# A change to a kernel

A Trainium2 kernel in Tile for eight cores. Each change is traced through the code before it is run; then its result is given, and at the end why.

## The inputs

From the reference program:

~~~python
D_MODEL = 1024
BATCH = 1
SEQ = 1024
DEPTH = 2
CTX_LEN = 256
GRID_W = 64
ROPE_BASE = 10000.0
NORM_EPS = 1e-6
NEG_INF = -1e30
A_HEADS = 8
A_KV_HEADS = 2
A_HEAD_DIM = 64
A_WIDTH = A_HEADS * A_HEAD_DIM
A_KV_WIDTH = A_KV_HEADS * A_HEAD_DIM
WINDOW = 128
A_BLOCK = 128
B_GROUPS = 8
B_WIDTH = D_MODEL // 2
B_GROUP_DIM = B_WIDTH // B_GROUPS
CHUNK = 128
EVEN_MIX = A_WIDTH + B_WIDTH
EVEN_SPLITS = [A_WIDTH, A_WIDTH + A_KV_WIDTH, A_WIDTH + 2 * A_KV_WIDTH,
               A_WIDTH + 2 * A_KV_WIDTH + B_WIDTH, A_WIDTH + 2 * A_KV_WIDTH + 2 * B_WIDTH]
EVEN_IN = A_WIDTH + 2 * A_KV_WIDTH + 2 * B_WIDTH + EVEN_MIX
C_HEADS = 16
C_NOPE = 64
C_ROPE = 32
C_V = 64
Q_RANK = 256
KV_RANK = 128
C_WIDTH = C_HEADS * C_V
ODD_SPLITS = [Q_RANK, Q_RANK + KV_RANK, Q_RANK + KV_RANK + C_ROPE]
ODD_IN = Q_RANK + KV_RANK + C_ROPE + C_WIDTH
Q_BLOCK = 128
N_EVEN = (DEPTH + 1) // 2
N_ODD = DEPTH // 2
kernel_name = 'hybrid_dit_window_gmlp_mla'
_drawn_inputs = setup_float32
def setup_float32(seed: int = 0) -> dict:
    key = jax.random.key(0)
    ks = jax.random.split(key, 24)
    f32 = jnp.float32
    def nrm(k, shape, s=1.0):
        return jax.random.normal(k, shape, f32) * s
    def w(k, shape, fan_in, g=1.0):
        return nrm(k, shape, g * fan_in ** -0.5)
    def gain(k, shape):
        return 1.0 + nrm(k, shape, 0.05)
    return {
        'x': nrm(ks[0], (BATCH, SEQ, D_MODEL)),
        'c': nrm(ks[1], (BATCH, D_MODEL)),
        'ctx': nrm(ks[2], (BATCH, CTX_LEN, D_MODEL)),
        'c_ctx': nrm(ks[3], (D_MODEL,)),
        'norm_g': gain(ks[4], (DEPTH, D_MODEL)),
        'w_ada': w(ks[5], (DEPTH, D_MODEL, 3 * D_MODEL), D_MODEL, 0.5),
        'b_ada': nrm(ks[6], (DEPTH, 3 * D_MODEL), 0.02),
        'w_in0': w(ks[7], (N_EVEN, D_MODEL, EVEN_IN), D_MODEL),
        'sink0': nrm(ks[8], (N_EVEN, A_HEADS), 0.5),
        'gm_ln_g': gain(ks[9], (N_EVEN, B_WIDTH)),
        'gm_ln_b': nrm(ks[10], (N_EVEN, B_WIDTH), 0.02),
        'gm_ws': w(ks[11], (N_EVEN, B_GROUPS, CHUNK, CHUNK), CHUNK),
        'gm_bs': 1.0 + nrm(ks[12], (N_EVEN, B_GROUPS, CHUNK), 0.02),
        'w_out0': w(ks[13], (N_EVEN, EVEN_MIX, D_MODEL), EVEN_MIX),
        'w_in1': w(ks[14], (N_ODD, D_MODEL, ODD_IN), D_MODEL),
        'q_norm': gain(ks[15], (N_ODD, Q_RANK)),
        'w_qb': w(ks[16], (N_ODD, Q_RANK, C_HEADS * (C_NOPE + C_ROPE)), Q_RANK),
        'kv_norm': gain(ks[17], (N_ODD, KV_RANK)),
        'w_kvb': w(ks[18], (N_ODD, KV_RANK, C_HEADS * (C_NOPE + C_V)), KV_RANK),
        'w_out1': w(ks[19], (N_ODD, C_WIDTH, D_MODEL), C_WIDTH),
        'final_g': gain(ks[20], (D_MODEL,)),
    }
def setup_float32(seed=0):
    import zlib
    import numpy as np
    out = dict(_drawn_inputs(seed))
    spreads = {}
    factors = {'ctx': 6.076,
     'norm_g': 4.853,
     'b_ada': 4.366,
     'sink0': 8.0,
     'gm_ln_g': 8.0,
     'gm_ln_b': 8.0,
     'gm_bs': 8.0,
     'q_norm': 8.0,
     'w_qb': 3.225,
     'kv_norm': 8.0}
    for name, (base, spread) in spreads.items():
        noise = np.random.default_rng([zlib.crc32(name.encode()), seed]).standard_normal(out[name].shape)
        drawn = base * np.exp(spread * noise) if base else spread * noise
        out[name] = __import__('jax').numpy.asarray(drawn.astype(out[name].dtype))
    for name, factor in factors.items():
        out[name] = (out[name] * factor).astype(out[name].dtype)
    return out
def setup_inputs():
    return {k: jnp.asarray(v).astype(jnp.bfloat16) for k, v in setup_float32(0).items()}
~~~

## The kernel

This version passes the check below. Parts that the changes do not touch are left out, as marked.

~~~python
from contextlib import ExitStack
import numpy as np
import ml_dtypes
from concourse import mybir
import concourse.bass as bass
F32, F16, BF = mybir.dt.float32, mybir.dt.float16, mybir.dt.bfloat16
ACTF = mybir.ActivationFunctionType
ALU = mybir.AluOpType
AX = mybir.AxisListType
G8 = [list(range(8))]
ALL = ("core_a", "core_b", "hbm")
EPS = 1e-6
NP, PR = 4, 32
BASE = set("cb tid_s sel zw tmk_s wo0 w1 wqb wkvb cs1 tkp_s half eps_t ones_b cbT cond xT cat x1 th thc wada1 M0 M1 A0 m0 m1".split())
def input_shard_spec():
    return {
        "x": (None, ALL, None),
        "ctx": (None, ALL, None),
        "w_ada": (None, None, ALL),
        "b_ada": (None, ALL),
        "w_qb": (None, None, ALL),
        "w_kvb": (None, None, ALL),
    }
def _rope_tables(pos_row, pos_col, d):
    half = d // 2
    inv = 10000.0 ** (-np.arange(half // 2, dtype=np.float32) / (half // 2))
    ar = pos_row[:, None].astype(np.float32) * inv[None]
    ac = pos_col[:, None].astype(np.float32) * inv[None]
    ang = np.concatenate([ar, ar, ac, ac], 1)
    return np.cos(ang).T, np.sin(ang).T
def _rot(d):
    half = d // 2
    q = half // 2
    r = np.zeros((d, d), np.float32)
    for b in (0, half):
        for j in range(q):
            r[b + q + j, b + j] = -1.0
            r[b + j, b + q + j] = 1.0
    return r
def _tables():
    n = 1024
    row, col = np.arange(n) // 64, np.arange(n) % 64
# ... lines 43 to 53 left out
    sel = np.zeros((128, 2, 96), np.float16)
# ... lines 55 to 79 left out
def kernel(tc, ins, outs):
    nc = tc.nc
    V, S, P, T, D = nc.vector, nc.scalar, nc.gpsimd, nc.tensor, nc.sync
    mm = T.matmul
# ... lines 84 to 86 left out
    with tc.sbuf_pool(name="sb", bufs=1) as sb, ExitStack() as es_late, ExitStack() as es_early:
        cur = [es_early.enter_context(tc.sbuf_pool(name="ea", bufs=1))]
        wk = es_early.enter_context(tc.sbuf_pool(name="wke", bufs=2))
        es_ps = ExitStack()
        ps = es_ps.enter_context(tc.psum_pool(name="ps", bufs=3))
        def t1(shape, dt, name):
            return (sb if name in BASE else cur[0]).tile(shape, dt, name=name)
        def pt(tag, shape=(128, 512), dt=F32):
            return ps.tile(list(shape), dt, name="p_" + tag, tag=tag, bufs={"s": 3, "st": 3, "o": 2}[tag])
        with tc.manual_schedule(engines={mybir.EngineType.SP}):
# ... lines 97 to 151 left out
            W = ins["w_out0"][0]
# ... lines 153 to 167 left out
        def after(insts, dep, why):
            for i in insts:
                tc.add_manual_dep(i.ins, dep.ins.name, mybir.DependencyInfo(mybir.DependencyClass.Sync, mybir.DependencyReason.DATA), reason=why)
        def order(b, a):
            tc.add_manual_dep(b.ins, a.ins.name, mybir.DependencyInfo(mybir.DependencyClass.NoSync, mybir.DependencyReason.DATA), reason="order")
# ... lines 173 to 190 left out
        zw = t1([128, 512], BF, "zw")
        P.memset(zw[:], 0.0)
        def warm(tile, n, rhs):
            for _ in range(n):
                mm(tile, zw[:, 0:128], rhs, start=True, stop=True)
# ... lines 196 to 204 left out
        V.scalar_tensor_tensor(out=cond[:], in0=th[:], scalar=1.0, in1=cbT[:, 0:16], op0=ALU.add, op1=ALU.mult)
        M = [t1([128, 8, 6], F32, f"M{l}") for l in range(2)]
        def ada(l):
            pm = pt("o", (128, 6))
            for j in range(3):
                for k in range(8):
                    mm(pm[:, 2 * j : 2 * j + 2], wada[l][:, k, 128 * j : 128 * j + 128], cond[:, k : 16 : 8], start=(k == 0), stop=(k == 7))
            m = t1([128, 6], F32, f"m{l}")
            bias = cbT[:, 16 + 3 * l : 19 + 3 * l].unsqueeze(2).to_broadcast([128, 3, 2])
            V.scalar_tensor_tensor(out=m[:].rearrange("p (j s) -> p j s", s=2), in0=pm[:].rearrange("p (j s) -> p j s", s=2), scalar=0.5, in1=bias, op0=ALU.mult, op1=ALU.add)
            return m
        def gather(pairs):
            with tc.collective(replica_groups=G8, shared_outs=[o for o, _ in pairs], sems=len(pairs)) as cc:
                incs = [cc.remote_dma_broadcast_einops(o, i, remote_sem=cc.sems[n], repeat="R p f -> S p R f") for n, (o, i) in enumerate(pairs)]
                trig = cc.last_trigger
                for n, (o, _) in enumerate(pairs):
                    cc.wait_inc(cc.sems[n], incs[n], acquire=[o])
            return trig
        def ada_cols(l):
            mv = M[l][:].rearrange("p r (j s) -> p (r j) s", s=2)
            A = t1([128, 8, 2], F32, f"A{l}")
            for s in range(2):
                V.scalar_tensor_tensor(out=A[:, :, s], in0=mv[:, 8:16, s], scalar=1.0, in1=cbT[:, 22 + 8 * l : 30 + 8 * l], op0=ALU.add, op1=ALU.mult)
            return A, mv[:, 0:8, :], mv[:, 16:24, :]
# ... lines 229 to 233 left out
        for i, (t, r) in enumerate(((xt, 128), (xo, 32))):
            scr = wk.tile([128, 1024], BF, name="scr")
# ... lines 236 to 238 left out
            xn = wk.tile([128, 1024], F16, name="xn")
# ... lines 240 to 256 left out
        V.tensor_tensor(out=hT[:, :, 128:160], in0=hT[:, :, 128:160], in1=A0[:, :, 1:2].to_broadcast([128, 8, 32]), op=ALU.mult)
        V.tensor_tensor(out=hT[:, :, 128:160], in0=hT[:, :, 128:160], in1=B0[:, :, 1:2].to_broadcast([128, 8, 32]), op=ALU.add)
# ... lines 259 to 279 left out
        V.tensor_tensor(out=kt1[:], in0=kraw[:], in1=cs0[:, 0:128], op=ALU.mult)
        V.tensor_tensor(out=kt2[:], in0=pkr[:], in1=cs0[:, 128:256], op=ALU.mult)
        V.tensor_tensor(out=kvx[:, 0, 0:128], in0=kt1[:], in1=kt2[:], op=ALU.add)
# ... lines 283 to 311 left out
        V.tensor_tensor(out=qt1[:], in0=qs[:, :, 0:128], in1=cs0[:, 0:128].unsqueeze(1).to_broadcast([128, 4, 128]), op=ALU.mult)
        V.tensor_tensor(out=qt2[:], in0=pqr[:], in1=cs0[:, 128:256].unsqueeze(1).to_broadcast([128, 4, 128]), op=ALU.mult)
# ... lines 314 to 322 left out
        V.tensor_reduce(out=mxc[:], in_=psc[:], axis=AX.X, op=ALU.max)
        for g in range(2):
# ... lines 325 to 332 left out
            V.tensor_reduce(out=mxs[:, 4 * g : 4 * g + 4, 1], in_=pb[:], axis=AX.X, op=ALU.max)
        pvt = pt("st", (128, 4, 128), F16)
        pvo = pt("st", (128, 128), F16)
        for j in range(4):
            T.transpose(pvt[:, j, :], vsel[:, j, :], ident)
        T.transpose(pvo[:], kvx[:, 1, 0:128], ident)
        S.copy(vx[:, 0:2, :, 0:64], pvt[:, 0:2].rearrange("p b (g c) -> p b g c", g=2))
        S.copy(vx[:, 2, :, 0:64], pvo[:].rearrange("p (g c) -> p g c", g=2))
        S.copy(vx[:, 3:5, :, 0:64], pvt[:, 2:4].rearrange("p b (g c) -> p b g c", g=2))
        mx8 = t1([128, 8], F32, "mx8")
        V.tensor_tensor(out=mx8[:], in0=mxs[:, :, 0], in1=mxs[:, :, 1], op=ALU.max)
        V.tensor_tensor(out=mx8[:], in0=mx8[:], in1=sinkB[:], op=ALU.max)
        V.tensor_tensor(out=mxc[:], in0=mxc[:], in1=sinkC[:], op=ALU.max)
# ... lines 346 to 348 left out
        es = t1([128, 10], F32, "es")
        V.tensor_tensor(out=es[:, 0:8], in0=sinkB[:], in1=nm[:, 0:8], op=ALU.add)
        V.tensor_tensor(out=es[:, 8:10], in0=sinkC[:], in1=nm[:, 8:10], op=ALU.add)
        gv = [t1([128, 512], F16, f"gv{j}") for j in range(2)]
        vvc = t1([128, 4, 32], F16, "vvc")
        vvc_all = t1([128, 8, 4, 32], F16, "vvc_all")
        pvc = pt("o", (128, 4, 32))
        for j in range(4):
            for k in range(8):
                mm(pvc[:, j, :], wvv[:, k, 128 * j : 128 * j + 128], hT[:, k, 128:160], start=(k == 0), stop=(k == 7))
        act(vvc[:], pvc[:], ACTF.Gelu)
        m1 = ada(1)
        trigv = gather([(vvc_all[:].rearrange("p r a f -> p r (a f)"), vvc[:].rearrange("p a f -> p (a f)")), (M[1][:], m1[:])])
        after(held_d, trigv, "exchange goes first")
        for g in range(2):
            row = 64 if g == 0 else 0
            pm_ = pt("s")
            for i in range(4):
                mm(pm_[:, 128 * i : 128 * i + 128], nm[:, 4 * g + i : 4 * g + i + 1].to_broadcast([128, 128]), ident, start=True, stop=True)
            S.copy(qA[g][row : row + 1, :, 0:128], pm_[row : row + 1, :].rearrange("p (i q) -> p i q", i=4))
            pc_ = pt("o", (128, 128))
            mm(pc_[:], nm[:, 8 + g : 9 + g].to_broadcast([128, 128]), ident, start=True, stop=True)
            V.tensor_copy(qC[g][row : row + 1, :, :], pc_[row : row + 1, :].rearrange("p (i q) -> p i q", i=4))
        pvv = pt("st")
        for k in range(8):
            mm(pvv[:], hT[:, k, 0:128], wvv[:, k, :], start=(k == 0), stop=(k == 7))
        act(gv[0][:], pvv[:], ACTF.Gelu)
        ug = t1([128, 4, 160], F16, "ug")
        for i0 in (0, 2):
            pu = pt("st", (128, 2, 160))
            for i in range(2):
                for k in range(8):
                    mm(pu[:, i, :], wu[:, k, 128 * (i0 + i) : 128 * (i0 + i) + 128], hT[:, k, :], start=(k == 0), stop=(k == 7))
            lastg = act(ug[:, i0 : i0 + 2, :], pu[:], ACTF.Gelu)
        bst = t1([128, 2, 6], F32, "bst")
        bmv = t1([128, 2, 2], F32, "bmv")
        brs = t1([128, 2], F32, "brs")
        def vnorm(j, src):
            V.bn_stats(out=bst[:, j, :], in_=src)
            V.bn_aggr(out=bmv[:, j, :], in_=bst[:, j, :])
            V.tensor_scalar_add(brs[:, j : j + 1], bmv[:, j, 1:2], EPS)
            P.tensor_tensor(out=brs[:, j : j + 1], in0=brs[:, j : j + 1], in1=half[:, 0:1], op=ALU.pow)
            V.tensor_scalar(out=gv[j][:], in0=src, scalar1=bmv[:, j, 0:1], scalar2=brs[:, j : j + 1], op0=ALU.subtract, op1=ALU.mult)
            V.tensor_tensor(out=gv[j][:], in0=gv[j][:], in1=lnG[:], op=ALU.mult)
            V.tensor_tensor(out=gv[j][:], in0=gv[j][:], in1=lnB[:], op=ALU.add)
        pw = pt("o", (128, 8, 128), BF)
        for g in range(8):
# ... lines 396 to 402 left out
        V.tensor_copy(wsT2[:], pw2[:])
        order(act(es[:], es[:], ACTF.Exp), lastg)
        cat = t1([128, 8, 160], F16, "cat")
        aR = t1([128, 8, 64], F16, "aR")
# ... lines 407 to 409 left out
        for g in range(2):
            pl = []
            for kb in range(5):
                p_ = pt("st")
                mm(p_[:], kA[g][:, 128 * kb : 128 * kb + 128], qA[g][:, :, 0:128], start=True, stop=(kb >= 2))
                if kb < 2:
                    mm(p_[:], identb, tmk_s[:, 256 + 128 * kb : 384 + 128 * kb].unsqueeze(1).to_broadcast([128, 4, 128]), start=False, stop=True)
                e_ = wk.tile([128, 512], F16, name="pe0", bufs=10)
                act(e_[:], p_[:], ACTF.Exp)
                pl.append(e_)
            pc = pt("st", (128, 2, 128))
            for kb in range(2):
                mm(pc[:, kb, :], kA[g][:, 384 + 128 * kb : 512 + 128 * kb], qC[g][:, :, :], start=True, stop=True)
            ec = wk.tile([128, 2, 128], F16, name="pe0c")
            act(ec[:], pc[:], ACTF.Exp)
            po = pt("o", (128, 4, 65))
            for i in range(4):
                for kb in range(5):
                    mm(po[:, i, :], pl[kb][:, 128 * i : 128 * i + 128], vx[:, kb, g, :], start=(kb == 0), stop=(kb == 4))
            V.tensor_tensor(out=den[:, 4 * g : 4 * g + 4], in0=po[:, :, 64], in1=es[:, 4 * g : 4 * g + 4], op=ALU.add)
            V.reciprocal(rin[:, 4 * g : 4 * g + 4], den[:, 4 * g : 4 * g + 4])
            V.tensor_tensor(out=aR[:, 4 * g : 4 * g + 4, :], in0=po[:, :, 0:64], in1=rin[:, 4 * g : 4 * g + 4].unsqueeze(2).to_broadcast([128, 4, 64]), op=ALU.mult)
            poc = pt("o", (128, 65))
            for kb in range(2):
                mm(poc[:], ec[:, kb, :], vx[:, 3 + kb, g, :], start=(kb == 0), stop=(kb == 1))
            V.tensor_tensor(out=den[:, 8 + g : 9 + g], in0=poc[:, 64:65], in1=es[:, 8 + g : 9 + g], op=ALU.add)
            V.reciprocal(rin[:, 8 + g : 9 + g], den[:, 8 + g : 9 + g])
            for d in range(2):
# ... lines 438 to 441 left out
        pat = t1([128, 4, 128], F16, "pat")
        S.copy(pat[:], patp[:])
        pacp = pt("s", (128, 4, 2, 32), F16)
        for g in range(2):
            T.transpose(pacp[:, 2 * g : 2 * g + 2].rearrange("p m d q -> p (m d q)"), acR[:, g].rearrange("p d c -> p (d c)"), ident)
        pac = t1([128, 4, 2, 32], F16, "pac")
        S.copy(pac[:], pacp[:])
        vvs = t1([128, 4, 4, 32], F16, "vvs")
        V.tensor_copy(vvs[:], vvc_all[:, bass.ds((pidv // 4) * 4, 4), :, :].rearrange("p r a f -> p a r f"))
# ... lines 451 to 456 left out
        for i0 in range(0, 8, 2):
            pg = pt("st", (128, 2, 160))
            for i in range(2):
                ch = i0 + i
                for k in range(8):
                    mm(pg[:, i, :], wg[:, k, 128 * ch : 128 * ch + 128], hT[:, k, :], start=(k == 0), stop=(k == 7))
            tg = wk.tile([128, 2, 160], F16, name="tg")
            tgl = act(tg[:], pg[:], ACTF.Tanh, scale=0.5)
            V.scalar_tensor_tensor(out=sg[:, i0 : i0 + 2, :], in0=tg[:], scalar=1.0, in1=pg[:], op0=ALU.add, op1=ALU.mult)
            if i0 >= 4:
                V.tensor_tensor(out=ug[:, i0 - 4 : i0 - 2, :], in0=ug[:, i0 - 4 : i0 - 2, :], in1=sg[:, i0 : i0 + 2, :], op=ALU.mult)
        for j in range(4):
            pz = pt("s", (128, 320))
            mm(pz[:, 0:256], gv[0][:, 128 * j : 128 * j + 128], wsT[:, 2 * j : 2 * j + 2, :], start=True, stop=False)
            mm(pz[:, 0:256], c128[:], bsB[:, 2 * j : 2 * j + 2, :], start=False, stop=True)
            mm(pz[:, 256:320], gv[1][:, 128 * j : 128 * j + 128], wsT2[:, 2 * j : 2 * j + 2, :], start=True, stop=False)
            mm(pz[:, 256:320], c128[:], bsC[:, 2 * j : 2 * j + 2, :], start=False, stop=True)
            for e in range(2):
                r = slice(64 * e, 64 * e + 64)
                V.scalar_tensor_tensor(out=cat[r, 4 + j, 0:128], in0=pz[r, 128 * e : 128 * e + 128], scalar=1.0 / 32, in1=ug[r, j, 0:128], op0=ALU.mult, op1=ALU.mult)
                V.scalar_tensor_tensor(out=cat[r, 4 + j, 128:160], in0=pz[r, 256 + 32 * e : 288 + 32 * e], scalar=1.0 / 32, in1=ug[r, j, 128:160], op0=ALU.mult, op1=ALU.mult)
        V.scalar_tensor_tensor(out=cat[:, 0:4, 0:128], in0=pat[:], scalar=1.0 / 32, in1=sg[:, 0:4, 0:128], op0=ALU.mult, op1=ALU.mult)
        for d in range(2):
            r = slice(64 * d, 64 * d + 64)
            V.scalar_tensor_tensor(out=cat[r, 0:4, 128:160], in0=pac[r, :, d, :], scalar=1.0 / 32, in1=sg[r, 0:4, 128:160], op0=ALU.mult, op1=ALU.mult)
        es_early.close()
        cur[0] = es_late.enter_context(tc.sbuf_pool(name="la", bufs=1, reuse_waits="tile"))
        wk = es_late.enter_context(tc.sbuf_pool(name="wkl", bufs=2, reuse_waits="tile"))
        wo1 = t1([128, 8, 1024], BF, "wo1")
        fgC = t1([128, 256], BF, "fgC")
        late = [
            D.dma_start(out=wo1[:], in_=ins["w_out1"][0].rearrange("(k p) n -> p k n", p=128)),
        ] + [
            D.dma_start(out=fgC[32 * n : 32 * n + 32, :], in_=ins["final_g"][256 * n : 256 * n + 256].partition_broadcast(32))
            for n in range(4)
        ]
        A1, B1, G1 = ada_cols(1)
        g1h = t1([128, 8], F16, "g1h")
        V.tensor_copy(g1h[:], G1[:, :, 0])
        gB = t1([128, 1024], F16, "gB")
        for n0 in (0, 4):
            pgb = pt("o")
            for n in range(4):
                mm(pgb[:, 128 * n : 128 * n + 128], g1h[:, n0 + n : n0 + n + 1].to_broadcast([128, 128]), ident, start=True, stop=True)
            S.copy(gB[:, 128 * n0 : 128 * n0 + 512], pgb[:])
        pre = S.preload_act_table_set("natural_log_exp_and_others")
        order(pre, tgl)
        g16 = t1([128, 8, 2], F32, "g16")
        V.tensor_scalar_mul(g16[:], G0, 16.0)
        x1 = t1([128, 8, 160], F16, "x1")
        pss = pt("o", (128, 160))
        for n in range(8):
            py = pt("st", (128, 160))
            for k in range(8):
                kk = (k + 4) % 8
                mm(py[:], wo0[:, kk, 128 * n : 128 * n + 128], cat[:, kk, :], start=(k == 0), stop=(k == 7))
            V.scalar_tensor_tensor(out=x1[:, n, 0:128], in0=py[:, 0:128], scalar=g16[:, n, 0:1], in1=xT[:, n, 0:128], op0=ALU.mult, op1=ALU.add)
            V.scalar_tensor_tensor(out=x1[:, n, 128:160], in0=py[:, 128:160], scalar=g16[:, n, 1:2], in1=xT[:, n, 128:160], op0=ALU.mult, op1=ALU.add)
            sq = wk.tile([128, 160], BF, name="sq")
            act(sq[:], x1[:, n, :], ACTF.Square)
            mm(pss[:], ones_b[:], sq[:], start=(n == 0), stop=(n == 7))
        rs1 = t1([128, 160], F32, "rs1")
        act(rs1[:], pss[:], ACTF.Ln, scale=1.0 / 1024, bias=eps_t[:])
        act(rs1[:], rs1[:], ACTF.Exp, scale=-0.5)
        h1 = t1([128, 8, 160], F16, "h1")
        for n in range(8):
            (P if n in (2, 5) else V).tensor_tensor(out=h1[:, n, :], in0=x1[:, n, :], in1=rs1[:], op=ALU.mult)
            V.tensor_scalar(out=h1[:, n, 128:160], in0=h1[:, n, 128:160], scalar1=A1[:, n, 1:2], scalar2=B1[:, n, 1:2], op0=ALU.mult, op1=ALU.add)
            if n % 2:
                V.tensor_scalar(out=h1[:, n, 0:128], in0=h1[:, n, 0:128], scalar1=A1[:, n, 0:1], scalar2=B1[:, n, 0:1], op0=ALU.mult, op1=ALU.add)
            else:
                act(h1[:, n, 0:128], h1[:, n, 0:128], ACTF.Identity, scale=A1[:, n, 0:1], bias=B1[:, n, 0:1])
        wkp = t1([128, 8, 128], BF, "wkp")
        P.memset(wkp[:, :, 0:64], 0.0)
        P.tensor_copy(wkp[:, :, 64:96], w1[:, :, 384:416])
        wr = wkp[:, :, 96:128].rearrange("p k (b s j) -> p k b s j", b=2, s=2)
        wsr = w1[:, :, 384:416].rearrange("p k (b s j) -> p k b s j", b=2, s=2)
        for b in range(2):
            P.tensor_copy(wr[:, :, b, 1, :], wsr[:, :, b, 0, :])
            P.tensor_scalar(out=wr[:, :, b, 0, :], in0=wsr[:, :, b, 1, :], scalar1=-1.0, scalar2=None, op0=ALU.mult)
        KT = [t1([97, 8, 160], F16, f"KT{h}") for h in range(2)]
        QT = [t1([97, 1024], F16, f"QT{h}") for h in range(2)]
        wqn = t1([128, 2, 2, 96], BF, "wqn")
        P.memset(wqn[:], 0.0)
        wqs = wqb[:].rearrange("p j (h c) -> p j h c", h=2)
        wpe = t1([128, 2, 2, 2, 32], BF, "wpe")
        for h in range(2):
            P.tensor_copy(wqn[:, :, h, 0:64], wqs[:, :, h, 0:64])
            src = wqs[:, :, h, 64:96]
            P.tensor_copy(wpe[:, :, 0, h, :], src)
            dst = wpe[:, :, 1, h, :].rearrange("p j (b s i) -> p j b s i", b=2, s=2)
            srs = src.rearrange("p j (b s i) -> p j b s i", b=2, s=2)
            for b in range(2):
                P.tensor_copy(dst[:, :, b, 1, :], srs[:, :, b, 0, :])
                P.tensor_scalar(out=dst[:, :, b, 0, :], in0=srs[:, :, b, 1, :], scalar1=-1.0, scalar2=None, op0=ALU.mult)
        wk2 = t1([128, 128], BF, "wk2")
        for h in range(2):
            P.tensor_copy(wk2[:, 64 * h : 64 * h + 64], wkvb[:, 128 * h : 128 * h + 64])
        cbq = t1([128, 2], F32, "cbq")
        P.tensor_scalar(out=cbq[:], in0=cbT[:, 38:40], scalar1=float(96.0 ** -0.5), scalar2=None, op0=ALU.mult)
        for h in range(2):
            P.memset(KT[h][96:97], 1.0)
        kvn = t1([128, 160], F16, "kvn")
        kvn_all = t1([128, 8, 160], F16, "kvn_all")
        kpe = t1([128, 160], F16, "kpe")
        qan = t1([128, 2, 128], F16, "qan")
        qan_all = t1([128, 8, 2, 128], F16, "qan_all")
        pkv = pt("st", (128, 160))
        for k in range(8):
            mm(pkv[:], w1[:, k, 256:384], h1[:, k, :], start=(k == 0), stop=(k == 7))
        pkp = pt("st", (128, 160))
        for k in range(8):
            mm(pkp[:], wkp[:, k, :], h1[:, k, :], start=(k == 0), stop=(k == 7))
        sqk = t1([128, 160], BF, "sqk")
        act(sqk[:], pkv[:], ACTF.Square)
        psk = pt("o", (128, 160))
        mm(psk[:], ones_b[:], sqk[:], start=True, stop=True)
        rk = t1([128, 160], F32, "rk")
        act(rk[:], psk[:], ACTF.Ln, scale=1.0 / 128, bias=eps_t[:])
        act(rk[:], rk[:], ACTF.Exp, scale=-0.5)
        V.scalar_tensor_tensor(out=kvn[:], in0=pkv[:], scalar=cbT[:, 40:41], in1=rk[:], op0=ALU.mult, op1=ALU.mult)
        kp1 = t1([128, 128], F16, "kp1")
        kp2 = t1([128, 128], F16, "kp2")
        V.tensor_tensor(out=kp1[64:96, :], in0=pkp[64:96, 0:128], in1=tkp_s[64:96, :], op=ALU.mult)
        V.tensor_tensor(out=kp2[64:96, :], in0=pkp[96:128, 0:128], in1=tkp_s[96:128, :], op=ALU.mult)
        V.tensor_tensor(out=kpe[64:96, 0:128], in0=kp1[64:96, :], in1=kp2[64:96, :], op=ALU.add)
        S.copy(kpe[64:96, 128:160], pkp[64:96, 128:160])
        pqa = pt("st", (128, 2, 128))
        for j in range(2):
            for k in range(8):
                mm(pqa[:, j, :], w1[:, k, 128 * j : 128 * j + 128], h1[:, k, 0:128], start=(k == 0), stop=(k == 7))
        sqq = t1([128, 2, 128], BF, "sqq")
        act(sqq[:], pqa[:], ACTF.Square)
        psq = pt("o", (128, 128))
        for j in range(2):
            mm(psq[:], ones_b[:], sqq[:, j, :], start=(j == 0), stop=(j == 1))
        rq = t1([128, 128], F32, "rq")
        act(rq[:], psq[:], ACTF.Ln, scale=1.0 / 256, bias=eps_t[:])
        act(rq[:], rq[:], ACTF.Exp, scale=-0.5)
        for j in range(2):
            V.scalar_tensor_tensor(out=qan[:, j, :], in0=pqa[:, j, :], scalar=cbq[:, j : j + 1], in1=rq[:], op0=ALU.mult, op1=ALU.mult)
        with tc.collective(replica_groups=G8, shared_outs=[kvn_all[:], KT[0][:], KT[1][:], qan_all[:]], sems=2) as cc:
            inc = cc.remote_dma_broadcast_einops(kvn_all[:], kvn[:], remote_sem=cc.sems[0], repeat="R p f -> S p R f")
            for h in range(2):
                inc += cc.remote_dma_broadcast_einops(KT[h][64:96], kpe[64:96, :], remote_sem=cc.sems[0], repeat="R p f -> S p R f")
            inc2 = cc.remote_dma_broadcast_einops(qan_all[:], qan[:], remote_sem=cc.sems[1], repeat="R p a f -> S p R a f")
            trig2 = cc.last_trigger
            cc.wait_inc(cc.sems[0], inc, acquire=[kvn_all[:], KT[0][64:96], KT[1][64:96]])
            cc.wait_inc(cc.sems[1], inc2, acquire=[qan_all[:]])
        sg1 = t1([128, 8, 128], F16, "sg1")
        for i0 in range(0, 8, 4):
            pg = pt("s", (128, 4, 128))
            for i in range(4):
                for k in range(8):
                    mm(pg[:, i, :], w1[:, k, 416 + 128 * (i0 + i) : 544 + 128 * (i0 + i)], h1[:, k, 0:128], start=(k == 0), stop=(k == 7))
            tg = wk.tile([128, 4, 128], F16, name="tg1")
            act(tg[:], pg[:], ACTF.Tanh, scale=0.5)
            V.scalar_tensor_tensor(out=sg1[:, i0 : i0 + 4, :], in0=tg[:], scalar=1.0, in1=pg[:], op0=ALU.add, op1=ALU.mult)
        w1g = t1([128, 8, 1024], F16, "w1g")
        for k in range(8):
            for n in (0, 512):
                P.tensor_tensor(out=w1g[:, k, n : n + 512], in0=wo1[:, k, n : n + 512], in1=gB[:, n : n + 512], op=ALU.mult)
        es_ps.close()
        ps2 = es_late.enter_context(tc.psum_pool(name="ps2", bufs=2, reuse_waits="tile"))
        def p2(tag, shape, dt=F32):
            return ps2.tile(list(shape), dt, name="p2_" + tag, tag=tag, bufs={"s": 2, "st": 2, "o": 2}[tag])
        kf = kvn_all[:].rearrange("p r f -> p (r f)")
        KTf = [KT[h][:].rearrange("p r f -> p (r f)") for h in range(2)]
        v1 = t1([128, 10, 2, 65], F16, "v1")
        P.memset(v1[:, :, :, 64:65], 1.0)
        wv = wkvb[:].rearrange("p (h s c) -> p h s c", h=2, s=2)[:, :, 1, :]
        kps = []
        def kprep():
            for a, n, tag in ((0, 1024, "s"), (1024, 256, "st")):
                pk = p2(tag, (128, n))
                for b in range(0, n, 512):
                    w_ = min(512, n - b)
                    mm(pk[:, b : b + w_], wk2[:], kf[:, a + b : a + b + w_], start=True, stop=True)
                kps.append((a, n, pk))
            V.tensor_copy(KTf[0][0:64, 0:512], kps[0][2][0:64, 0:512])
            S.copy(KTf[0][0:64, 512:1024], kps[0][2][0:64, 512:1024])
            V.tensor_copy(KTf[0][0:64, 1024:1280], kps[1][2][0:64, :])
        def kprep2():
            S.copy(KTf[1][0:64, 1024:1280], kps[1][2][64:128, :])
            S.copy(KTf[1][0:64, 0:1024], kps[0][2][64:128, :])
        def vprep():
            for b0, nb in ((0, 4), (4, 4), (8, 2)):
                pv = p2("st", (128, nb, 128))
                for b in range(nb):
                    kb = b0 + b
                    mm(pv[:, b, :], kf[:, 128 * kb : 128 * kb + 128], wv, start=True, stop=True)
                S.copy(v1[:, b0 : b0 + nb, :, 0:64], pv[:].rearrange("p b (h c) -> p b h c", h=2))
        def qprep(t):
            cols = slice(256 * t, 256 * t + 256)
            qv = [qan_all[:, :, j, PR * t : PR * t + PR] for j in range(2)]
            pp = p2("o", (128, 256))
            for j in range(2):
                mm(pp[:], wpe[:, j].rearrange("p a h c -> p (a h c)"), qv[j], start=(j == 0), stop=(j == 1))
            prod = wk.tile([128, 256], F16, name="prod")
            V.tensor_tensor(out=prod[:], in0=pp[:], in1=cs1[:, cols], op=ALU.mult)
            pq = p2("o", (96, 2, 256))
            for h in range(2):
                for j in range(2):
                    mm(pq[:, h, :], wqn[:, j, h], qv[j], start=(j == 0), stop=False)
                mm(pq[:, h, :], sel[:, h], prod[:], start=False, stop=True)
            for h in range(2):
                S.copy(QT[h][0:96, cols], pq[:, h, :])
        cat1 = t1([128, 8, 128], F16, "cat1")
        fold = t1([128, 128], F32, "fold")
        for n in range(4):
            P.tensor_copy(fold[:, 32 * n : 32 * n + 32], ident[:, 0:32])
            for m in range(1, 4):
                P.tensor_tensor(out=fold[:, 32 * n : 32 * n + 32], in0=fold[:, 32 * n : 32 * n + 32], in1=ident[:, 32 * m : 32 * m + 32], op=ALU.add)
        outv = outs[0][0].rearrange("(r p) f -> p r f", p=128)
        units = [(t, h) for t in range(NP) for h in range(2)]
        NU = len(units)
        o16 = [t1([128, 2, 2, 64], F16, f"o16_{t}") for t in range(NP)]
        m3s, tails, pls, oTs, oAs, pys = {}, {}, {}, {}, {}, {}
        def s_part(u, d):
            t, h = units[u]
            if d == 0:
                m3s[u] = wk.tile([128, 2, 2], F32, name="m3")
            p_ = p2("s", (128, 1024))
            if d < 2:
                q_ = QT[h][0:96, 256 * t + 128 * d : 256 * t + 128 * d + 128]
                for a in (0, 512):
                    mm(p_[:, a : a + 512], q_, KTf[h][0:96, a : a + 512], start=True, stop=True)
                V.tensor_reduce(out=m3s[u][:, d, 0:1], in_=p_[:], axis=AX.X, op=ALU.max)
            else:
                for e in range(2):
                    q_ = QT[h][0:96, 256 * t + 128 * e : 256 * t + 128 * e + 128]
                    mm(p_[:, 256 * e : 256 * e + 256], q_, KTf[h][0:96, 1024:1280], start=True, stop=True)
                V.tensor_reduce(out=m3s[u][:, :, 1], in_=p_[:, 0:512].rearrange("p (a b) -> p a b", a=2), axis=AX.X, op=ALU.max)
                nm1 = wk.tile([128, 2], F16, name="nm1")
                V.tensor_reduce(out=nm1[:], in_=m3s[u][:], axis=AX.X, op=ALU.max, negate=True)
                tails[u] = (p_, nm1)
        def m_part(u):
            t, h = units[u]
            p_, nm1 = tails.pop(u)
            for b in range(2):
                mm(p_[:, 512 + 128 * b : 640 + 128 * b], nm1[:, b : b + 1].to_broadcast([128, 128]), ident, start=True, stop=True)
            S.copy(QT[h][96:97, 256 * t : 256 * t + 256], p_[96:97, 512:768])
        def st_part(u, i):
            t, h = units[u]
            p_ = p2("st", (128, 2, 256))
            for d in range(2):
                kb = 2 * i + d
                mm(p_[:, d, :], KTf[h][0:97, 128 * kb : 128 * kb + 128], QT[h][0:97, 256 * t : 256 * t + 256], start=True, stop=True)
            e_ = wk.tile([128, 2, 256], F16, name="pe1", bufs=15)
            act(e_[:], p_[:], ACTF.Exp)
            pls.setdefault(u, []).extend([e_[:, d, :] for d in range(2)])
        def av_part(u):
            t, h = units[u]
            pl = pls.pop(u)
            po = p2("o", (128, 2, 65))
            for b in range(2):
                for kb in range(10):
                    mm(po[:, b, :], pl[kb][:, 128 * b : 128 * b + 128], v1[:, kb, h, :], start=(kb == 0), stop=(kb == 9))
            ri = wk.tile([128, 2], F32, name="ri")
            V.reciprocal(ri[:], po[:, :, 64])
            V.tensor_tensor(out=o16[t][:, :, h, :], in0=po[:, :, 0:64], in1=ri[:].unsqueeze(2).to_broadcast([128, 2, 64]), op=ALU.mult)
        def x_part(t):
            oT = t1([128, 256], F16, f"oT{t}")
            oA = t1([128, 8, PR], F16, f"oA{t}")
            pot = p2("o", (128, 2, 128), F16)
            for b in range(2):
                T.transpose(pot[:, b, :], o16[t][:, b].rearrange("p h c -> p (h c)"), ident)
            S.copy(oT[:], pot[:].rearrange("p a b -> p (a b)"))
            with tc.collective(replica_groups=G8, shared_outs=[oA[:]], sems=1) as cc:
                i_ = cc.remote_dma_broadcast_einops(oA[:], oT[:], remote_sem=cc.sems[0], rearrange="R p (S f) -> S p R f", sizes={"S": 8})
                cc.wait_inc(cc.sems[0], i_, acquire=[oA[:]])
            oAs[t] = oA
        def c_part(t):
            a = PR * t
            V.scalar_tensor_tensor(out=cat1[:, :, a : a + PR], in0=oAs.pop(t)[:], scalar=0.5, in1=sg1[:, :, a : a + PR], op0=ALU.mult, op1=ALU.mult)
        def y_part(t):
            a = PR * t
            py = p2("o", (128, 256))
            for c in range(2):
                for n in range(4):
                    mm(py[32 * n : 32 * n + 32, 128 * c : 128 * c + 128], x1[:, 2 * n + c, a : a + 32], ident, start=(c == 0), stop=False, tile_position=(0, 32 * n), skip_group_check=True)
            for k in range(8):
                for n in range(4):
                    mm(py[32 * n : 32 * n + 32, :], cat1[:, k, a : a + 32], w1g[:, k, 256 * n : 256 * n + 256], start=False, stop=(k == 7), tile_position=(0, 32 * n), skip_group_check=True)
            scr = wk.tile([128, 256], BF, name="scr3")
            sf = t1([128, 2], F32, f"sf{t}")
            act(scr[:], py[:], ACTF.Square, accum_out=sf[:, 0:1])
            pys[t] = (py, sf)
        def f_part(t):
            py, sf = pys[t]
            pf = p2("o", (128, 1))
            mm(pf[:], fold[:], sf[:, 0:1], start=True, stop=True)
            V.tensor_scalar(out=sf[:, 1:2], in0=pf[:], scalar1=1.0 / 1024, scalar2=EPS, op0=ALU.mult, op1=ALU.add)
            P.tensor_tensor(out=sf[:, 1:2], in0=sf[:, 1:2], in1=half[:, 0:1], op=ALU.pow)
        def z_part(t):
            a = PR * t
            py, sf = pys.pop(t)
            outr = t1([128, 256], BF, f"outr{t}")
            V.scalar_tensor_tensor(out=outr[:], in0=py[:], scalar=sf[:, 1:2], in1=fgC[:], op0=ALU.mult, op1=ALU.mult)
            oall = t1([128, 8, 256], BF, f"oall{t}")
            with tc.collective(replica_groups=G8, shared_outs=[oall[:]], sems=1) as cc:
                i_ = cc.remote_dma_broadcast_einops(oall[:], outr[:], remote_sem=cc.sems[0], repeat="R p f -> S p R f")
                cc.wait_inc(cc.sems[0], i_, acquire=[oall[:]])
            for n in range(4):
                (D if n % 2 or t < NP - 1 else S).dma_start(out=outv[a : a + 32, :, 256 * n : 256 * n + 256], in_=oall[32 * n : 32 * n + 32])
        ET = mybir.EngineType
        with tc.manual_schedule(engines={ET.PE, ET.DVE, ET.Activation, ET.Pool}):
            kprep()
            qprep(0)
            s_part(0, 0)
            kprep2()
            s_part(0, 1)
            s_part(0, 2)
            s_part(1, 0)
            vprep()
            m_part(0)
            for u in range(NU):
                st_part(u, 0)
                st_part(u, 1)
                if u % 2 == 1 and u >= 3:
                    x_part((u - 3) // 2)
                if u % 2 == 0 and u >= 4:
                    y_part((u - 4) // 2)
                if u % 2 == 1 and u >= 5:
                    z_part((u - 5) // 2)
                if u + 1 < NU:
                    s_part(u + 1, 1)
                st_part(u, 2)
                st_part(u, 3)
                if u % 2 == 0 and u // 2 + 1 < NP:
                    qprep(u // 2 + 1)
                if u + 1 < NU:
                    s_part(u + 1, 2)
                st_part(u, 4)
                if u + 2 < NU:
                    s_part(u + 2, 0)
                if u >= 1:
                    av_part(u - 1)
                if u % 2 == 1 and u >= 3:
                    c_part((u - 3) // 2)
                if u % 2 == 0 and u >= 4:
                    f_part((u - 4) // 2)
                if u + 1 < NU:
                    m_part(u + 1)
            av_part(NU - 1)
            x_part(NP - 1)
            y_part(NP - 2)
            f_part(NP - 2)
            z_part(NP - 2)
            c_part(NP - 1)
            y_part(NP - 1)
            f_part(NP - 1)
            z_part(NP - 1)
~~~

## The check

Each version is built for the chip and then run in the instruction-level simulator with its race detector on. The run must end, and the outputs must be finite and agree with the reference within bounds. A version can fail by a data race, a semaphore race, a deadlock, NaN or inf, wrong values, a read of memory that it has not written, or a refusal by the build. The simulator fills memory that was never written with NaN and refuses most reads of bytes that still belong to an earlier tile. Tile gives a tile its slot at its first write; tiles of one tag take their slots in the order in which the code first writes them, while other ready work may be reordered; a deadlock over slots is found when the kernel is built.

## Change 1, to the kernel above

~~~diff
--- before.py
+++ after.py
@@ -504,6 +504,7 @@
         g16 = t1([128, 8, 2], F32, "g16")
         V.tensor_scalar_mul(g16[:], G0, 16.0)
         x1 = t1([128, 8, 160], F16, "x1")
+        x1a = t1([128, 8, 160], F16, "x1a")
         pss = pt("o", (128, 160))
         for n in range(8):
             py = pt("st", (128, 160))
@@ -514,18 +515,22 @@
             V.scalar_tensor_tensor(out=x1[:, n, 128:160], in0=py[:, 128:160], scalar=g16[:, n, 1:2], in1=xT[:, n, 128:160], op0=ALU.mult, op1=ALU.add)
             sq = wk.tile([128, 160], BF, name="sq")
             act(sq[:], x1[:, n, :], ACTF.Square)
+            act(x1a[:, n, 0:128], x1[:, n, 0:128], ACTF.Copy, scale=A1[:, n, 0:1])
+            P.tensor_scalar(out=x1a[:, n, 128:160], in0=x1[:, n, 128:160], scalar1=A1[:, n, 1:2], scalar2=None, op0=ALU.mult)
             mm(pss[:], ones_b[:], sq[:], start=(n == 0), stop=(n == 7))
         rs1 = t1([128, 160], F32, "rs1")
+        rs1h = t1([128, 160], F16, "rs1h")
         act(rs1[:], pss[:], ACTF.Ln, scale=1.0 / 1024, bias=eps_t[:])
-        act(rs1[:], rs1[:], ACTF.Exp, scale=-0.5)
+        act(rs1h[:], rs1[:], ACTF.Exp, scale=-0.5)
         h1 = t1([128, 8, 160], F16, "h1")
-        for n in range(8):
-            (P if n in (2, 5) else V).tensor_tensor(out=h1[:, n, :], in0=x1[:, n, :], in1=rs1[:], op=ALU.mult)
-            V.tensor_scalar(out=h1[:, n, 128:160], in0=h1[:, n, 128:160], scalar1=A1[:, n, 1:2], scalar2=B1[:, n, 1:2], op0=ALU.mult, op1=ALU.add)
-            if n % 2:
-                V.tensor_scalar(out=h1[:, n, 0:128], in0=h1[:, n, 0:128], scalar1=A1[:, n, 0:1], scalar2=B1[:, n, 0:1], op0=ALU.mult, op1=ALU.add)
-            else:
-                act(h1[:, n, 0:128], h1[:, n, 0:128], ACTF.Identity, scale=A1[:, n, 0:1], bias=B1[:, n, 0:1])
+        for n in range(0, 8, 2):
+            V.tensor_tensor(out=h1[:, n : n + 2, :], in0=x1a[:, n : n + 2, :], in1=rs1h[:].unsqueeze(1).to_broadcast([128, 2, 160]), op=ALU.mult)
+            V.tensor_tensor(out=h1[:, n : n + 2, 128:160], in0=h1[:, n : n + 2, 128:160], in1=B1[:, n : n + 2, 1:2].to_broadcast([128, 2, 32]), op=ALU.add)
+            for m in (n, n + 1):
+                if m in (0, 3, 5):
+                    act(h1[:, m, 0:128], h1[:, m, 0:128], ACTF.Identity, bias=B1[:, m, 0:1])
+                else:
+                    V.tensor_scalar(out=h1[:, m, 0:128], in0=h1[:, m, 0:128], scalar1=B1[:, m, 0:1], scalar2=None, op0=ALU.add)
         wkp = t1([128, 8, 128], BF, "wkp")
         P.memset(wkp[:, :, 0:64], 0.0)
         P.tensor_copy(wkp[:, :, 64:96], w1[:, :, 384:416])
@@ -596,9 +601,10 @@
         for j in range(2):
             V.scalar_tensor_tensor(out=qan[:, j, :], in0=pqa[:, j, :], scalar=cbq[:, j : j + 1], in1=rq[:], op0=ALU.mult, op1=ALU.mult)
         with tc.collective(replica_groups=G8, shared_outs=[kvn_all[:], KT[0][:], KT[1][:], qan_all[:]], sems=2) as cc:
-            inc = cc.remote_dma_broadcast_einops(kvn_all[:], kvn[:], remote_sem=cc.sems[0], repeat="R p f -> S p R f")
+            inc = 0
             for h in range(2):
                 inc += cc.remote_dma_broadcast_einops(KT[h][64:96], kpe[64:96, :], remote_sem=cc.sems[0], repeat="R p f -> S p R f")
+            inc += cc.remote_dma_broadcast_einops(kvn_all[:], kvn[:], remote_sem=cc.sems[0], repeat="R p f -> S p R f")
             inc2 = cc.remote_dma_broadcast_einops(qan_all[:], qan[:], remote_sem=cc.sems[1], repeat="R p a f -> S p R a f")
             trig2 = cc.last_trigger
             cc.wait_inc(cc.sems[0], inc, acquire=[kvn_all[:], KT[0][64:96], KT[1][64:96]])
@@ -626,19 +632,20 @@
         P.memset(v1[:, :, :, 64:65], 1.0)
         wv = wkvb[:].rearrange("p (h s c) -> p h s c", h=2, s=2)[:, :, 1, :]
         kps = []
+        def fill(n, tag):
+            p_ = p2(tag, (128, 512))
+            for _ in range(n):
+                mm(p_[:], zw[:, 0:128], zw[:], start=True, stop=True)
         def kprep():
-            for a, n, tag in ((0, 1024, "s"), (1024, 256, "st")):
+            for a, n, tag in ((0, 512, "s"), (512, 512, "st"), (1024, 256, "st")):
                 pk = p2(tag, (128, n))
-                for b in range(0, n, 512):
-                    w_ = min(512, n - b)
-                    mm(pk[:, b : b + w_], wk2[:], kf[:, a + b : a + b + w_], start=True, stop=True)
+                mm(pk[:], wk2[:], kf[:, a : a + n], start=True, stop=True)
                 kps.append((a, n, pk))
-            V.tensor_copy(KTf[0][0:64, 0:512], kps[0][2][0:64, 0:512])
-            S.copy(KTf[0][0:64, 512:1024], kps[0][2][0:64, 512:1024])
-            V.tensor_copy(KTf[0][0:64, 1024:1280], kps[1][2][0:64, :])
+            for i, (a, n, pk) in enumerate(kps):
+                (S.copy if i == 1 else V.tensor_copy)(KTf[0][0:64, a : a + n], pk[0:64, :])
         def kprep2():
-            S.copy(KTf[1][0:64, 1024:1280], kps[1][2][64:128, :])
-            S.copy(KTf[1][0:64, 0:1024], kps[0][2][64:128, :])
+            for i, (a, n, pk) in enumerate(kps):
+                (V.tensor_copy if i == 0 else S.copy)(KTf[1][0:64, a : a + n], pk[64:128, :])
         def vprep():
             for b0, nb in ((0, 4), (4, 4), (8, 2)):
                 pv = p2("st", (128, nb, 128))
@@ -646,21 +653,21 @@
                     kb = b0 + b
                     mm(pv[:, b, :], kf[:, 128 * kb : 128 * kb + 128], wv, start=True, stop=True)
                 S.copy(v1[:, b0 : b0 + nb, :, 0:64], pv[:].rearrange("p b (h c) -> p b h c", h=2))
-        def qprep(t):
-            cols = slice(256 * t, 256 * t + 256)
-            qv = [qan_all[:, :, j, PR * t : PR * t + PR] for j in range(2)]
+        prods = {}
+        def qprep_a(t):
             pp = p2("o", (128, 256))
             for j in range(2):
-                mm(pp[:], wpe[:, j].rearrange("p a h c -> p (a h c)"), qv[j], start=(j == 0), stop=(j == 1))
-            prod = wk.tile([128, 256], F16, name="prod")
-            V.tensor_tensor(out=prod[:], in0=pp[:], in1=cs1[:, cols], op=ALU.mult)
+                mm(pp[:], wpe[:, j].rearrange("p a h c -> p (a h c)"), qan_all[:, :, j, PR * t : PR * t + PR], start=(j == 0), stop=(j == 1))
+            prods[t] = wk.tile([128, 256], F16, name="prod")
+            V.tensor_tensor(out=prods[t][:], in0=pp[:], in1=cs1[:, 256 * t : 256 * t + 256], op=ALU.mult)
+        def qprep_b(t):
             pq = p2("o", (96, 2, 256))
             for h in range(2):
                 for j in range(2):
-                    mm(pq[:, h, :], wqn[:, j, h], qv[j], start=(j == 0), stop=False)
-                mm(pq[:, h, :], sel[:, h], prod[:], start=False, stop=True)
+                    mm(pq[:, h, :], wqn[:, j, h], qan_all[:, :, j, PR * t : PR * t + PR], start=(j == 0), stop=False)
+                mm(pq[:, h, :], sel[:, h], prods[t][:], start=False, stop=True)
             for h in range(2):
-                S.copy(QT[h][0:96, cols], pq[:, h, :])
+                S.copy(QT[h][0:96, 256 * t : 256 * t + 256], pq[:, h, :])
         cat1 = t1([128, 8, 128], F16, "cat1")
         fold = t1([128, 128], F32, "fold")
         for n in range(4):
@@ -762,31 +769,38 @@
         ET = mybir.EngineType
         with tc.manual_schedule(engines={ET.PE, ET.DVE, ET.Activation, ET.Pool}):
             kprep()
-            qprep(0)
+            qprep_a(0)
+            fill(3, "s")
+            qprep_b(0)
             s_part(0, 0)
             kprep2()
             s_part(0, 1)
+            qprep_a(1)
             s_part(0, 2)
+            qprep_b(1)
             s_part(1, 0)
-            vprep()
             m_part(0)
             for u in range(NU):
                 st_part(u, 0)
                 st_part(u, 1)
+                if u + 1 < NU:
+                    s_part(u + 1, 1)
+                if u == 0:
+                    vprep()
+                if u % 2 == 1 and u >= 5:
+                    z_part((u - 5) // 2)
                 if u % 2 == 1 and u >= 3:
                     x_part((u - 3) // 2)
+                if u in (1, 3):
+                    qprep_a((u + 3) // 2)
+                st_part(u, 2)
+                st_part(u, 3)
+                if u + 1 < NU:
+                    s_part(u + 1, 2)
+                if u in (1, 3):
+                    qprep_b((u + 3) // 2)
                 if u % 2 == 0 and u >= 4:
                     y_part((u - 4) // 2)
-                if u % 2 == 1 and u >= 5:
-                    z_part((u - 5) // 2)
-                if u + 1 < NU:
-                    s_part(u + 1, 1)
-                st_part(u, 2)
-                st_part(u, 3)
-                if u % 2 == 0 and u // 2 + 1 < NP:
-                    qprep(u // 2 + 1)
-                if u + 1 < NU:
-                    s_part(u + 1, 2)
                 st_part(u, 4)
                 if u + 2 < NU:
                     s_part(u + 2, 0)
@@ -794,15 +808,16 @@
                     av_part(u - 1)
                 if u % 2 == 1 and u >= 3:
                     c_part((u - 3) // 2)
+                if u + 1 < NU:
+                    m_part(u + 1)
                 if u % 2 == 0 and u >= 4:
                     f_part((u - 4) // 2)
-                if u + 1 < NU:
-                    m_part(u + 1)
             av_part(NU - 1)
             x_part(NP - 1)
             y_part(NP - 2)
             f_part(NP - 2)
             z_part(NP - 2)
+            fill(3, "st")
             c_part(NP - 1)
             y_part(NP - 1)
             f_part(NP - 1)
~~~

### Trace

1. The hunks in order.
 - Hunks 1 and 2 add `x1a` [128,8,160] F16 (2560 B per partition) and `rs1h` [128,160] F16 (320 B). The gain A1 moves before the norm factor, and h1 is formed in pairs of n.
 - Hunk 3 sends the two `kpe` broadcasts before `kvn` on `cc.sems[0]`, starting from `inc = 0`.
 - Hunk 4 adds `fill` and splits the first K tile into a 512-column "s" tile and a 512-column "st" tile. It also shares the copies of `kprep2` between two engines.
 - Hunk 5 splits `qprep` into `qprep_a` and `qprep_b`, with `prods`.
 - Hunks 6 and 7 reorder the manual schedule: `vprep` goes into u=0, z before x, y after `s_part(u+1,2)`, m before f, and a `fill(3,"st")` sits in the tail.

2. The algebra of hunk 2. Before: (x1·rs1)·A1 + B1. After: (x1·A1)·rs1h + B1. Columns 0:128 use A1[:, n, 0:1] and columns 128:160 use A1[:, n, 1:2], as before. At n=0 the pair add covers channels 0 and 1 of columns 128:160. Columns 0:128 are finished by m=0 (ScalarE) and m=1 (VectorE). At n=4, m=4 goes to VectorE and m=5 to ScalarE; at n=6, m=6 and m=7 both go to VectorE. Every m gets B1 exactly once. The value is the same in exact arithmetic.

3. Are the new operands legal? `B1[:, n : n + 2, 1:2].to_broadcast([128, 2, 32])` has the form of the passing `B0[:, :, 1:2].to_broadcast([128, 8, 32])`. `rs1h[:].unsqueeze(1).to_broadcast([128, 2, 160])` is like the cs0 broadcast. The Pool `tensor_scalar` touches x1, A1 and x1a, all SBUF. The Trainium skill does not forbid its pointer scalar on Pool. `ACTF.Copy` with a pointer scale: ACTIVATE takes scale as an immediate or a [128,1] pointer, and the skill's ScalarE page lists copy among the cheap functions held by every set, so the preloaded log/exp set stays valid. The helper `act` is in left-out lines; the printed calls already pass it a pointer scale and bias together.

4. Range and precision. g16 = 16·G0 against the 1/32 in cat and the doubled gate returns x1 to its true size, roughly tens, with peaks of hundreds. A1 is near 4.9 times (1+scale), perhaps 12 at most. x1a then stays in the thousands, under 65504. rs1h is of order 0.01 to 0.1, normal in F16. Does its rounding, about 5e-4, disturb the sharp logits of this layer? The error is common to a token, and the following kv and q normalisations remove most of it. The rounding of x1a is independent per channel and of the size h1 already carried. The movement is small beside the bf16 weights.

5. Who writes x1a before it is read? Per n, ScalarE writes 0:128 and Pool 128:160, both after the two x1 writes. The pair multiply reads channels n and n+1, complete after the loop. rs1 is written by Ln and read by Exp into rs1h, and no later line reads rs1. This part is outside the manual schedule and the tile dependencies order it. The growth is 2880 B in the late pool, which reopens over the closed early pool; a full total cannot be formed.

6. The collective. `inc` begins at 0 and gathers three terms, as before in a different order. The wait uses the sum and acquires the same three regions, and sems[1] is unchanged. No wait can be met by a partial set, because the threshold is the total. `trig2` still follows the qan broadcast.

7. PSUM capacity. "s" has 2 slots of 4096 B, four banks. "st" has two slots of one bank and "o" two of one bank: eight banks. `pk` of 512 F32 is 2048 B, one bank, and so are the `fill` tiles.

8. "s" slots by hand. kps[0] takes A and is held until `kprep2`. `fill(3,"s")` takes B. `s_part(0, 0)` is third, and `kprep2` stands after it in the manual order. Does it wait for A for ever? The fill tile's only accessors are its three matmuls, already issued on PE, so B is free to be given again. Would a strict rotation demand A? The passing code answers: at u=4 `y_part` holds one "o" slot until `z_part` at u=5, `av_part` takes the other and `f_part` needs a third tile in between. Rotation would have stuck there. Slots come from a free pool, so s_part(0,0) gets B, with its write behind the fill on the same queue. Then its reduce frees B for s_part(0,1), and `kprep2` frees A for s_part(0,2).
 Afterwards (0,2) is held until m_part(0), and (1,0) takes the other slot. At u=0, (1,1) comes and goes, (1,2) is held, (2,0) uses the other, and m_part(1) frees the first. At u=6 only (7,1) and (7,2) remain. No cycle.

9. "st" slots. kps[1] and kps[2] hold both until `kprep2`; no "st" tile is written in between, since the fill there uses "s". At u=0 st_part(0,0) and (0,1) take both. vprep's three tiles follow as ScalarE runs Exp and then the copies in the same order. The tail fill finds the slots free after the last Exp. It is never read, and its source `zw` is memset and lives in the base pool.

10. "o" slots. qprep_a(0) is freed by its VectorE multiply and qprep_b(0) by two ScalarE copies. qprep_a(1) and qprep_b(1) use one slot at a time. At u=4 y(0) holds one; av(3) and then f(0) pass through the other. At u=5 z(0) now stands first in the written order; its VectorE read may free py only after PE reaches x_part(1), but x_part(1) can take the other slot, which f(0) gives back. At u=6 y(1), av(5) and f(1) behave alike, and z(1) is at u=7. In the tail z(2) stands before y(3), and y(3) can also take the slot that f(2) gives back.

11. QT and v1 timing. t=1 is written before the loop and first read by s_part(2,0) at u=0. t=2 is written at u=1, read at u=2 by s_part(4,0). t=3 is written at u=3, read at u=4 by s_part(6,0). `qprep_a` stands before `qprep_b` each time, and `prods` has two buffers with one live. v1 is filled at u=0 and first read by av_part(0) at u=1. The qan wait is acquired in the collective before any of this.

12. Copies in `kprep` and `kprep2`. i=0,1,2 cover columns 0:512, 512:1024 and 1024:1280 for both heads. VectorE now reads pk[64:128] and writes partitions 0:64; it has one tensor input, so the two-SBUF-input quadrant hazard does not arise. Each pk tile has one reader engine at a time: tile 0 VectorE twice, tile 1 ScalarE twice, tile 2 VectorE then ScalarE, a same-bank pair the tile tracking serialises.

13. Loop reordering and engines. x_part(0) at u=3 needs av(0) and av(1), done by u=2; c_part(0) ends u=3 and y_part(0) is at u=4. m_part before f_part changes only independent work: f needs y of the same trip, already issued. z before x swaps two collectives identically on all cores, and z(0) needs f(0) from u=4. x(1) needs av(3) from u=4, so neither needs the other's data.

14. Weighing. No certain fault appears. The riskiest change is the "s" fill while kps[0] is held; it is closed by the free-slot behaviour that y, av and f already require. The remaining doubts are the Copy with a pointer scale through the unseen `act`, and numeric tolerance. The forecast is a pass.

Verdict before the run: it passes the check (chance of passing: 80 in 100).

### Result

The version passed the check.

## Why change 1 passed

A near version deadlocked:

~~~text
concourse.bass_interp.DeadlockException: Deadlock detected!
Tile p2_st_1370 (needed by I-1371, InstMatmult from kernel.py::638) is waiting for a slot of tag 'st' of pool 'ps2' (bufs=2); all of that tag's slots are held by p2_st_1358, p2_st_1360.
If the tiles on a line above must be live at the same time, raise bufs= for their tag or give some of them another tag.
Core 0, ins I-1372, InstMatmult from kernel.py::638 deadlocked waiting for instruction I-1371, InstMatmult from kernel.py::638 to start in instruction I-1372
Core 0, ins I-1373, InstMatmult from kernel.py::638 deadlocked waiting for instruction I-1372, InstMatmult from kernel.py::638 to start in instruction I-1373
[cut]
~~~

From that version to this one:

~~~diff
--- before.py
+++ after.py
@@ -633,6 +633,6 @@
         wv = wkvb[:].rearrange("p (h s c) -> p h s c", h=2, s=2)[:, :, 1, :]
         kps = []
-        def fill(n):
-            p_ = p2("st", (128, 512))
+        def fill(n, tag):
+            p_ = p2(tag, (128, 512))
             for _ in range(n):
                 mm(p_[:], zw[:, 0:128], zw[:], start=True, stop=True)
@@ -771,5 +771,5 @@
             kprep()
             qprep_a(0)
-            fill(3)
+            fill(3, "s")
             qprep_b(0)
             s_part(0, 0)
@@ -818,5 +818,5 @@
             f_part(NP - 2)
             z_part(NP - 2)
-            fill(3)
+            fill(3, "st")
             c_part(NP - 1)
             y_part(NP - 1)
~~~

The easiest place to break is the warm-up filler, issued while the K tiles are still held. `kprep` now writes `kps[0]` in tag "s" and both `kps[1]` and `kps[2]` in tag "st", which has two slots. `kprep2` still reads `pk[64:128, :]`, so neither "st" slot is free before it.

The near version's `fill` hard-coded `p2("st", (128, 512))`. The message has an "st" tile for the matmult I-1371 waiting while both slots are held by p2_st_1358 and p2_st_1360. These are `kps[1]` and `kps[2]`, the only "st" tiles that the code writes in this pool before the first filler. The manual schedule closes the cycle. PE cannot pass the filler to `qprep_b(0)`. The `S.copy` of `pq` therefore cannot run, and `kprep2`'s ScalarE copies, which would free those slots, stand behind it.

`fill(3, "s")` avoids this. `kps[0]` holds one "s" slot and the filler takes the other; only its own matmuls use that tile, so `s_part(0, 0)` can take the slot next. Its reduce frees that slot again and lets `kprep2`'s VectorE copy run and release `kps[0]`, so `s_part(0, 1)` and `s_part(0, 2)` find slots. The rule, that a tile waits for a free slot of its tag, is the message's. The tail `fill(3, "st")` comes after the last `st_part`, when only Exp reads still hold those slots.

On a chip. No chip run of this version is shown, and a pass in the simulator leaves that open.

The trace in hindsight. The forecast was right. Steps 8 and 9 decided it: the filler takes the free "s" slot, and "no "st" tile is written in between". Step 9 did not spell out the PE-to-ScalarE cycle that an "st" filler would close. One false detail: step 13 says "c_part(0) ends u=3"; `m_part(4)` follows it in that trip, harmlessly. Step 3 rested partly on the left-out `act` and on a rule not found; the pass settles that the builder takes the Copy scale and the Pool pointer scalar. Step 4's magnitudes were guesses; the pass settles only that the result is within bounds on these inputs.

To carry over. When a filler or other scratch tile is added to a manual schedule, count who holds each slot of its tag at that point, and check whether their releasing instructions stand behind work that needs the filler's engine to move on.
